# A change to a kernel

A Trainium2 kernel in Tile. Each change is traced through the code before it is run; then its result is given, and at the end why.

## The inputs

From the reference program:

~~~python
D_MODEL = 2048
BATCH = 1
SEQ = 256
DEPTH = 1
CTX_LEN = 256
GRID_W = 64
MIX = D_MODEL
N_GROUPS = 4
GROUP = MIX // N_GROUPS
CHUNK = 64
EPS = 1e-6
GLA_HEADS = 4
GLA_DV = GROUP // GLA_HEADS
GLA_DK = GLA_DV // 2
GLA_LR = 16
GLA_TAU = 16.0
GDN_HEADS = 4
GDN_DK = GROUP // GDN_HEADS
GDN_DV = GDN_DK
CONV_W = 3
RW_HEAD = 64
RW_HEADS = GROUP // RW_HEAD
RW_DECAY_LR = 32
RW_A_LR = 32
RW_GATE_LR = 96
RW_DECAY_SCALE = math.exp(-0.5)
RW_GN_EPS = 64e-5
FFN = -(-(8 * D_MODEL) // (3 * 256)) * 256
PROJ_WIDTHS = (
    GLA_HEADS * GLA_DK, GLA_HEADS * GLA_DK, GROUP, GROUP, GLA_LR,
    3 * GROUP, GROUP, 2 * GDN_HEADS, 2 * GDN_HEADS,
    GROUP, GROUP, GROUP,
    3 * GROUP, RW_DECAY_LR + RW_A_LR, RW_GATE_LR,
)
PROJ = sum(PROJ_WIDTHS)
kernel_name = 'hybrid_parallel_groups_flow_block'
_first_inputs = setup_inputs
_narrow_inputs = setup_inputs
~~~

The reference program's inputs, by name, type and shape:

~~~text
x: float32 [1, 256, 2048]
c: float32 [1, 2048]
ctx: float32 [1, 256, 2048]
c_ctx: float32 [2048]
ada_w: float32 [1, 2048, 12288]
ada_b: float32 [1, 12288]
norm1_g: float32 [1, 2048]
norm2_g: float32 [1, 2048]
w_in: float32 [1, 2048, 6848]
w_out: float32 [1, 2048, 2048]
gla_a_up: float32 [1, 2, 16, 256]
gla_a_b: float32 [1, 2, 256]
gla_norm_g: float32 [1, 128]
gdn_conv: float32 [1, 3, 1536]
gdn_a_log: float32 [1, 2, 4]
gdn_dt_bias: float32 [1, 2, 4]
gdn_norm_g: float32 [1, 128]
sc_conv: float32 [1, 3, 512]
rw_mu_rkv: float32 [1, 2, 1536]
rw_mu_wa: float32 [1, 2, 64]
rw_w0: float32 [1, 2, 512]
rw_w2: float32 [1, 2, 32, 512]
rw_a0: float32 [1, 2, 512]
rw_a2: float32 [1, 2, 32, 512]
rw_g2: float32 [1, 96, 512]
rw_kk: float32 [1, 512]
rw_ka: float32 [1, 512]
rw_rk: float32 [1, 8, 64]
rw_gn_w: float32 [1, 512]
rw_gn_b: float32 [1, 512]
ffn_w_gu: float32 [1, 2048, 11264]
ffn_w_down: float32 [1, 5632, 2048]
final_g: float32 [2048]
~~~

## The kernel

This version passes the check below. Parts that the changes do not touch are left out, as marked.

~~~python
import math
from contextlib import ExitStack
import numpy as np
import concourse.bass as bass
import concourse.tile as tile
from concourse import mybir
from concourse._compat import with_exitstack
F32 = mybir.dt.float32
F32R = mybir.dt.float32r
AF = mybir.ActivationFunctionType
ALU = mybir.AluOpType
PSUM = bass.MemoryType.PSUM
DRAM = bass.MemoryType.DRAM
P = 128
D = 2048
KT = D // P
T = 256
# ... lines 18 to 122 left out
    first = a[:, :, 0:2].transpose(3, 1, 0, 2, 4).reshape(KT * P, KT * 2 * P)
# ... lines 124 to 133 left out
def block_kernel(ctx: ExitStack, tc: tile.TileContext, x, cx, ada_first, ada_later, ada_b, w_in, w_early, w_out,
                 w_gu, w_down, final_g, consts, params, small, out):
    nc = tc.nc
    V, A, G, TE = nc.vector, nc.scalar, nc.gpsimd, nc.tensor
# ... lines 138 to 142 left out
    def mk(pool, shape, tag, bufs=None, dt=F32):
        pool = sub.get(tag[:3], pool) if pool is sub.get("mx") else pool
        return pool.tile(list(shape), dt, tag=tag, name=nm(tag), bufs=bufs)
    def act(o, i, f, scale=1.0, bias=0.0):
        return A.activation(o, i, f, bias=bias, scale=scale)
    def acopy(o, i, scale=None):
        if scale is None:
            A.activation(o, i, AF.Copy)
        else:
            A.activation(o, i, AF.Copy, scale=scale)
    def tt(o, a, b, op, e=None):
        (e or V).tensor_tensor(out=o, in0=a, in1=b, op=op)
    def ts(o, a, s1, op0, s2=None, op1=None, e=None):
        if s2 is None:
            (e or V).tensor_scalar(out=o, in0=a, scalar1=s1, scalar2=None, op0=op0)
        else:
            (e or V).tensor_scalar(out=o, in0=a, scalar1=s1, scalar2=s2, op0=op0, op1=op1)
    def stt(o, a, s, b, op0, op1, e=None):
        (e or V).scalar_tensor_tensor(out=o, in0=a, scalar=s, in1=b, op0=op0, op1=op1)
    def mm(o, l, r, start=True, stop=True):
        return TE.matmul(o, l, r, start=start, stop=stop)
    def bcast(ap, axis, n):
        a = ap.unsqueeze(axis)
        shp = list(a.shape)
        shp[axis] = n
        return a.to_broadcast(shp)
    MUL, ADD, SUB, MIN, MAX = ALU.mult, ALU.add, ALU.subtract, ALU.min, ALU.max
    keep = ctx.enter_context(tc.tile_pool(name="keep", bufs=1))
# ... lines 171 to 173 left out
    ident = mk(keep, [P, P], "ident")
    ones = mk(keep, [P, P], "ones")
# ... lines 176 to 183 left out
    def pc(name, i=0, n=1, lo=0, hi=P):
        return par[lo:hi, POFF[name] + i:POFF[name] + i + n]
# ... lines 186 to 191 left out
    def split(raw, who, pool=None):
# ... lines 193 to 202 left out
    def logsig(o, zin, tmp, lo=0, hi=P, bias=0.0, badd=None):
        act(tmp, zin, AF.Abs, bias=bias)
        act(tmp, tmp, AF.Exp, scale=-1.0)
# ... lines 206 to 211 left out
    def rsqrt(o, i, scale, eps):
        act(o, i, AF.Ln, scale=scale, bias=cst[eps])
        act(o, o, AF.Exp, scale=-0.5)
    gate_dram = mk(dram, [1, D], "gated")
    def ada_pieces(ci, bank_of, tmp):
# ... lines 217 to 228 left out
        def finish():
            ps = st["ps"]
            row = wraw()
            if ci == 2:
                G.memset(row, 0.0)
                for g in range(4):
                    nc.sync.dma_start(row[32 * g:32 * g + 1, :], ada_b[0:1, ci * D + g * 512: ci * D + (g + 1) * 512])
                tt(row, ps, row, ADD)
                for g in range(4):
                    nc.sync.dma_start(gate_dram[0:1, g * 512:(g + 1) * 512], row[32 * g:32 * g + 1, :])
                return
            acopy(row, ps)
            pt = bank_of([P, 4, 4, 32])
            for b in range(4):
                TE.transpose(pt[:, b].rearrange("p a c -> p (a c)"), row[:, b * P:(b + 1) * P], ident)
            t = modB if ci == 3 else modA
            tt(t[:, 2, :].rearrange("p (g b) -> p g b", b=4), pt[:, :, :, 0].rearrange("p b g -> p g b"),
               pc("adab", ci * 16, 16).rearrange("p (g b) -> p g b", b=4), ADD)
            if ci == 4:
                stt(t[:, 2, :], t[:, 2, :], 1.0, pc("n2g", 0, 16), ADD, MUL)
# ... lines 249 to 252 left out
        A.activation(junk, src, AF.Square, accum_out=ss)
# ... lines 254 to 263 left out
    kp = mix.enter_context(tc.tile_pool(name="kp", bufs=1, reuse_waits="tile"))
    C = mk(kp, [P, NCONST - P], "consts")
    sw = mk(kp, [P, 3072], "sw")
# ... lines 267 to 269 left out
    onesbd, istack = cc("onesbd"), cc("istack", 64)
    strict = [cc("strict0", 64), cc("strict1", 64)]
    caus = [cc("caus0"), cc("caus1")]
    dlm = [cc("dl0"), cc("dl1")]
# ... lines 274 to 278 left out
    class Ring:
# ... lines 280 to 286 left out
        def next(self):
            self.i += 1
            return self.t[self.i % len(self.t)]
    bd = [Ring(kp, f"bd{i}_", [P, 4, 2, 64], 1) for i in range(4)]
# ... lines 291 to 299 left out
    with ExitStack() as st:
        s0 = st.enter_context(tc.tile_pool(name="s0", bufs=1))
        ps0 = st.enter_context(tc.tile_pool(name="ps0", bufs=1, space=PSUM))
# ... lines 303 to 322 left out
        def turn(xs, k2):
            pt = mk(ps0, [P, 2, T], "pt", 1)
# ... lines 325 to 329 left out
        with tc.tile_pool(name="s1", bufs=1, reuse_waits="tile") as s1:
# ... lines 331 to 333 left out
        s2 = st.enter_context(tc.tile_pool(name="s2", bufs=1, reuse_waits="tile"))
        acc = [mk(ps0, [P, 2, T], f"acc{i}") for i in range((NE + 1) // 2)]
        done = [open_bank(t.rearrange("p a b -> p (a b)")) for t in acc]
        def first_vectors(kt):
# ... lines 338 to 349 left out
            pm = mk(ps0, [P, 2, 2], "pt", 1)
# ... lines 351 to 369 left out
        for kt in range(KT):
# ... lines 371 to 411 left out
    with mix:
# ... lines 413 to 428 left out
        def put_state(key, t):
            SD[key] = mk(dram, [P, P], "sd_" + "_".join(map(str, key)))
            A.dma_start(SD[key], t)
        def get_state(key, tag):
            t = mk(mx, [P, P], tag, 2)
            nc.sync.dma_start(t, SD[key])
            return t
        pb = mix.enter_context(tc.tile_pool(name="pb", bufs=1, space=PSUM))
        mx = mix.enter_context(tc.tile_pool(name="mx", bufs=1, reuse_waits="tile"))
        sub["mx"] = mx
        cur = ["b"]
        def PB(shape, tag="e"):
            tag = tag if tag == "big" else tag + cur[0]
            return mk(pb, shape, tag, 2 if tag in ("big", "ea") else 1)
# ... lines 443 to 452 left out
        def load_nT():
# ... lines 454 to 463 left out
            for kt in range(KT):
# ... lines 465 to 469 left out
                pt = PB([P, T], "big")
# ... lines 471 to 501 left out
        def t1(tag, bufs=1):
            return mk(mx, [P, T], tag, bufs)
# ... lines 504 to 509 left out
        def fetch(name, i, tag, bufs=1, s=1):
            t = t1(tag, bufs)
            if (s, name, i) in XR:
                nc.sync.dma_start(t, XR[s, name, i])
            else:
                G.tensor_copy(t, HAND[name])
            return t
        def sigmoid(o):
            act(o, o, AF.Exp, scale=-1.0)
            act(o, o, AF.Ln, bias=cst["one"])
            act(o, o, AF.Exp, scale=-1.0)
        def silu_to(o, z, tag):
            tmp = t1(tag, 1)
# ... lines 523 to 534 stand in the diff
                acopy(dq[sl], nL[sl, :, sl])
            dg = mk(mx, [P, 4, 16], iv + "D", 1)
            ts(dg, dq[:, :, 0:16], even, MUL)
            stt(dg, dq[:, :, 16:32], odd, dg, MUL, ADD)
            dx = mk(mx, [P, 4, 15], iv + "d", 1)
            for low, us in groups.items():
                us_ = slice(us[0], us[-1] + 1)
                a, b = (dg[:, us_, 0:15], dg[:, us_, 14::-1]) if low else (dg[:, us_, 1:16], dg[:, us_, 15:0:-1])
                ts(dx[:, us_], b, lo8, MUL)
                stt(dx[:, us_], a, hi8, dx[:, us_], MUL, ADD)
            sel = mk(mx, [P, 4, 8, 15], iv + "R", 1)
            tt(sel, bcast(dx, 2, 8), row8.unsqueeze(1).unsqueeze(3).to_broadcast([P, 4, 8, 15]), MUL)
            pr = PB([P, 480])
# ... lines 548 to 554 stand in the diff
            for st in range(15):
                n = i = 15 - st
# ... lines 557 to 564 stand in the diff
                   blk16.unsqueeze(1).unsqueeze(3).to_broadcast([P, len(us), 8, 16]), MUL)
            nxt = iv + "XT", 1 if len(levels) == 2 and rhs is not None else 2
            XT = mk(mx, [P, 4, P], *nxt)
            pt = PB([P, 4, P], "l")
            for c in range(4):
                TE.transpose(pt[:, c], X[:, c], ident)
            acopy(XT, pt)
            for b in levels:
                last = b == levels[-1]
                Lo = mk(mx, [P, 4, P], iv + "L", 1)
                tt(Lo, nL, bcast(lev[b], 1, 4), MUL)
                if last and rhs is not None:
                    pa = PB([P, 4, w], "l")
                    for c in range(4):
                        mm(pa[:, c], X[:, c], rhs[:, c])
                    a = mk(mx, [P, 4, P], iv + "W", 1)
# ... lines 581 to 587 left out
                    for c in range(4):
                        mm(pa[:, c], X[:, c], g[:, c, :w])
                    acopy(out, pa)
                    return
                pv = PB([P, 4, P], "l")
                for c in range(4):
                    mm(pv[:, c], Lo[:, c], XT[:, c])
                W = mk(mx, [P, 4, P], iv + "W", 1)
                tt(W, pv, idb, ADD)
                px = PB([P, 4, P], "l")
                for c in range(4):
# ... lines 599 to 605 stand in the diff
                    acopy(XTn, pxt)
                    XT = XTn
                acopy(Xn, px)
                X = Xn
            return X
        def smalls(sm):
            cur[0] = "b"
            smd = []
            for d in range(2):
                t = mk(mx, [P, T], f"smd{d}", 2)
                G.memset(t, 0.0)
                smd.append(t)
            V.tensor_copy(smd[0][0:16], sm[0:16])
            for d in range(2):
                t = smd[d]
                ts(t[64:128], sm[64:128], om_mus[64:128, d:d + 1], MUL)
# ... lines 622 to 648 left out
            for c in range(2):
                pt = PB([P, 3, P])
# ... lines 651 to 653 left out
            cum = mk(mx, [P, 2, 4, 2], "gcum", 2)
            beta = mk(mx, [P, 2, 4, 2], "gbeta", 2)
# ... lines 656 to 670 left out
            kes = mk(mx, [P, 2, 4, 2], "gkes", 2)
            tt(kes, end, cum, SUB)
            act(kes, kes, AF.Exp)
            dec = mk(mx, [P, 2, 4, 2], "gdec", 2)
            act(dec, end, AF.Exp)
            nbe = mk(mx, [P, 2, 4, 2], "gnbe", 2)
            act(nbe, cum, AF.Exp)
            nb = mk(mx, [P, 2, 4, 2], "gnb", 2)
# ... lines 679 to 692 left out
        def shift(o, src, col_i, d):
            acopy(o, src, scale=om_mu[:, col_i:col_i + 1])
            mu = pc("mu", col_i)
            if d == 0:
                stt(o[:, 1:], src[:, :T - 1], mu, o[:, 1:], MUL, ADD)
            else:
                stt(o[:, :T - 1], src[:, 1:], mu, o[:, :T - 1], MUL, ADD)
        def c64(ap):
            return ap.rearrange("p (c t) -> p c t", t=64)
        def halves(dst, src, eng):
            for hh in range(2):
                sl = slice(64 * hh, 64 * hh + 64)
                if eng is A:
                    acopy(dst[sl, :, hh, :], src[sl])
                elif eng is G:
# ... lines 708 to 713 stand in the diff
                A.dma_start(Y[i], y)
                return
# ... lines 716 to 732 stand in the diff
                mm(pn, onesbd, sq)
                ri = sq
                rsqrt(ri, pn, 1.0, "eps")
                kk = t1("rw_kk")
# ... lines 737 to 785 stand in the diff
                plv = pl.rearrange("p c (q j) -> p (c q) j", q=2)
                for hh in range(2):
# ... lines 788 to 818 stand in the diff
                for hh in range(2):
                    sl = slice(64 * hh, 64 * hh + 64)
                    tt(KH[sl, :, hh, :], pka[sl, :, 0:64], ka[sl, :, 0:64], ADD)
                if s == 1:
                    Ah = mk(mx, [P, 4, 64], "rw_Ah", 1)
                    tt(Ah, pka[:, :, 64:P], ka[:, :, 64:P], ADD)
                pe = PB([P, 4, w], "l")
                for c in range(4):
                    mm(pe[:, c], kt_[:, c], F[:, c, :w])
                for hh in range(2):
                    sl = slice(64 * hh, 64 * hh + 64)
# ... lines 830 to 839 stand in the diff
                    if n < 3 or s == 0:
                        mm(pS, f2(KH[:, c]), vt[:, c], True, S is None)
                        if S is not None:
                            mm(pS, f2(EB[:, c]), S, False, True)
                    if s == 1:
                        mm(po, vt[:, c], Ah[:, c], True, False)
# ... lines 846 to 876 stand in the diff
                stt(o[:, 1:], z[:, :T - 1], taps[0], o[:, 1:], MUL, ADD)
                stt(o[:, :T - 1], z[:, 1:], taps[2], o[:, :T - 1], MUL, ADD)
            else:
                ov, zv = c64(o), c64(z)
# ... lines 881 to 887 stand in the diff
                o = t1(tag, 1)
                silu_to(o, t, "gd_silu")
                return o
            def l2(t, scale):
                sq = t1("gd_sq", 1)
                act(sq, t, AF.Square)
                pn = PB([P, T])
                mm(pn, ones, sq)
                rsqrt(sq, pn, 1.0, "eps")
                if scale == 1.0:
# ... lines 898 to 1017 stand in the diff
            if s == 1:
                v = mk(mx, [P, 4, 2, 64], "gd_tok", 2)
                for hh in range(2):
                    acopy(v[:, :, hh, :], c64(pvs[hh]))
                q = raw["q"]
                bd = []
                for tag in ("gd_Fb", "gd_Fg"):
                    t = mk(mx, [P, 4, 2, P], tag, 1)
                    G.memset(t, 0.0)
                    tv = t.rearrange("p (u c) h j -> p u c (h j)", u=2)
                    bd += [tv[:, u].rearrange("p c (x h j) -> p (c x) h j", x=2, h=2) for u in range(2)]
                QB, KI, KE, AB = bd
                y = mk(mx, [P, 4, 2, 64], "gd_qe", 1)
                pt = PB([P, 4, P])
                for c in range(4):
                    TE.transpose(pt[:, c], v[:, c].rearrange("p a b -> p (a b)"), ident)
            else:
                v = mk(mx, [P, 2, 2, P], "gd_tok", 2)
                for hh in range(2):
                    acopy(v[:, :, hh, :], pvs[hh].rearrange("p (c t) -> p c t", t=P))
                pt = PB([P, 4, P])
# ... lines 1039 to 1045 stand in the diff
                w0 = 2048 + d * 256 + p * P
                mm(pz, sw[:, w0:w0 + P], sm["smd"][0])
                f, tmp = t1("gd_k"), t1("gd_silu")
                b = pc("ab", d * 2 + p)
                logsig(f, pz, tmp, bias=b, badd=b)
                cum = tmp
                runsum(cum, f, d, z64 if s == 1 else ones[:, 0:1].to_broadcast([P, T]))
                if s == 0:
                    e16 = mk(mx, [P, 1], "gd_e", 2)
                    ts(e16, cum[:, T - 1:T] if d == 0 else cum[:, 0:1], 1.0 / 16, MUL)
                    ke = f
                    act(ke, cum, AF.Exp, scale=-1.0 / 16, bias=e16)
                    tt(ke, ke, k, MUL)
                    pt = PB([P, 2, P])
                    for c in range(2):
                        TE.transpose(pt[:, c], ke[:, c * P:(c + 1) * P], ident)
                    kt_ = mk(mx, [P, 4, P], "gd_dl", 2)
                    acopy(kt_[:, :2], pt)
                    pS = PB([P, 2, P])
# ... lines 1065 to 1067 left out
                    S = mk(mx, [P, P], f"gd_S{d}", 2)
# ... lines 1069 to 1091 left out
                pt = PB([P, 4, P])
                for c in range(4):
                    TE.transpose(pt[:, c], KE[:, c].rearrange("p a b -> p (a b)"), ident)
                kt_ = mk(mx, [P, 4, P], "gd_dl", 2)
                acopy(kt_, pt)
                S = get_state(("gl", p, d), f"gd_S{d}")
                for n, c in enumerate((0, 1, 2, 3) if d == 0 else (3, 2, 1, 0)):
                    pc_ = PB([P, 2, P], "l")
# ... lines 1100 to 1103 left out
                    if n < 3:
                        Sn = mk(mx, [P, P], f"gd_S{d}", 2)
                        stt(Sn, S, last[:, c:c + 1], pc_[:, 1], MUL, ADD)
                        S = Sn
                    yc = y[:, c].rearrange("p h j -> p (h j)")
# ... lines 1109 to 1115 left out
            sq = mk(mx, [P, 512], "gd_tok", 2)
            act(sq, f4(y), AF.Square)
            pn = PB([P, 512], "l")
            mm(pn, ones, sq)
            rsqrt(sq, pn, 1.0 / P, "eps")
            stt(f4(y), f4(y), pc("glag"), sq, MUL, MUL)
            for hh in range(2):
                zg = t1("gd_q")
                silu_to(zg, raw["r"][hh](), "gd_v")
                yo = t1("y_o", 2)
                tt(c64(yo), y[:, :, hh, :], c64(zg), MUL)
                put_y(2 * p + hh, yo)
        def short_conv(t, nHL):
            cc_ = t1("xs", 2)
            acopy(cc_, pcol(nHL, "c_c", t))
            pr = t1("xs", 2)
# ... lines 1132 to 1153 stand in the diff
                raw.update(q=fetch("g_q", p, "gd_rq"),
                           r=[lambda hh=hh: fetch("g_r", 2 * p + hh, ("gd_rv", "gd_c")[hh]) for hh in range(2)])
            gla(p, s, raw, sms[s])
        def park(names, s=1):
            for n, i in names:
                spill(nHL, n, i, s)
        rws = ExitStack()
        for key, name, stack in (("gd_", "gd", mix), ("ivb", "ivb", mix), ("iva", "iva", rws), ("rw_", "rw", rws)):
            sub[key] = stack.enter_context(tc.tile_pool(name=name, bufs=1, reuse_waits="tile"))
        dkv = ("d_k", "d_v")
# ... lines 1164 to 1166 left out
        first = {n: fetch(n, 0, t, b, 0) for n, t, b in
                 (("r_k", "rw_kraw", 2), ("r_v", "rw_vraw", 2), ("d_k", "gd_rk", 1), ("d_v", "gd_rv", 1))}
        hand.close()
        rings = rws.enter_context(tc.tile_pool(name="rings", bufs=1, reuse_waits="tile"))
        bdLM = Ring(rings, "bdLM", [P, 4, 2, 2, 64], 2)
        bdKh = Ring(rings, "bdKh", [P, 4, 2, 64], 1)
        bdE = Ring(rings, "bdE", [P, 4, 2, 64], 1)
# ... lines 1174 to 1176 left out
        rg = None
        for tok in ORDER:
            st, _, ofs = tok.partition(":")
            with tc.high_priority(offset=int(ofs)) if ofs else ExitStack():
                c, low = int(st[-1]), st[:2].lower()
# ... lines 1182 to 1188 left out
                elif low == "xx":
                    if c == 0:
                        nHL = load_nT()
                        smx = t1("rgate")
                        acopy(smx, proj(nHL, ("small", 0)))
                    else:
                        sms[1] = smalls(smx)
                        prg = pcol(nHL, "r_g", 0)
                        rg, tmp = t1("rgate"), t1("gd_k")
                        logsig(rg, prg, tmp)
                        act(rg, rg, AF.Exp)
                elif low == "ff":
                    for f in feed:
                        f()
                    del feed[:]
# ... lines 1204 to 1215 stand in the diff
        for j in range(2):
            nc.sync.dma_start(h1[:, j], x[j * P:(j + 1) * P, :])
        g2 = mk(yp, [P, D], "g2")
        gate_bc(0, g2)
        for i in (12, 13, 14, 15, 4, 5, 6):
            yr = mk(yp, [P, T], "yr", 3)
            nc.sync.dma_start(yr, Y[i])
            acopy(yH[i], yr)
            tt(yL[i], yr, yH[i].bitcast(F32), SUB)
        ss = [mk(yp, [P, 4], f"ss{j}", 1) for j in range(2)]
# ... lines 1226 to 1243 left out
        cur[0] = "a"
# ... lines 1245 to 1257 left out
        cur[0] = "b"
        rB = mk(yp, [P, T], "yr", 3)
        acopy(rB, token_scale(ss, "l", lambda: mk(yp, [P, T], "yr", 3)))
        cur[0] = "a"
        for k2 in range(KT // 2):
            pt = PB([P, 2, T], ("big", "l", "big", "e", "e")[k2 % 5])
# ... lines 1264 to 1280 left out
    ps2 = ctx.enter_context(tc.tile_pool(name="ps2", bufs=1, space=PSUM, reuse_waits="tile"))
# ... lines 1282 to 1286 left out
        kt, q = divmod(i, 4)
        raw = mk(narrow[0], [P, 512], "wraw", narrow[3])
# ... lines 1289 to 1295 left out
    for f in range(FT):
# ... lines 1297 to 1300 left out
        pg = [mk(ps2, [P, 2, T], "acc", 8) for _ in range(2)]
# ... lines 1302 to 1333 left out
        sl = slice(q * 512, (q + 1) * 512)
# ... lines 1335 to 1338 left out
    for b in range(4):
        sl = slice(b * 512, (b + 1) * 512)
        acc = [mk(ps2, [P, 512], "acc", 8) for _ in range(2)]
        kept = []
        for k2 in range(FT // 2):
# ... lines 1344 to 1351 left out
            for j, (k2, wh, wl) in [(j, w) for j in range(2) for w in kept] if len(kept) == 4 else \
                    [(j, (k2, wh, wl)) for j in range(2)] if not tail else ():
                for k in range(2):
                    kt, cs = 2 * k2 + k, slice(k * 512, (k + 1) * 512)
# ... lines 1356 to 1364 left out
        V.tensor_reduce(out=r, in_=ss[j], axis=mybir.AxisListType.X, op=ADD)
# ... lines 1366 to 1398 left out
~~~

## The check

Each version is built for the chip and then run in the instruction-level simulator with its race detector on. The run must end, and the outputs must be finite and agree with the reference within bounds. A version can fail by a data race, a semaphore race, a deadlock, NaN or inf, wrong values, a read of memory that it has not written, or a refusal by the build. The simulator fills memory that was never written with NaN and refuses most reads of bytes that still belong to an earlier tile. Tile gives a tile its slot at its first write; tiles of one tag take their slots in the order in which the code first writes them, while other ready work may be reordered; a deadlock over slots is found when the kernel is built.

## Change 1, to the kernel above

~~~diff
--- before.py
+++ after.py
@@ -523,12 +523,14 @@
             ts(tmp, z, -87.0, MAX)
             sigmoid(tmp)
             tt(o, z, tmp, MUL)
-        def inverse(nL, levels, lowers, rhs=None, out=None, w=P):
-            iv = "iv" + cur[0]
-            idb = bcast(ident, 1, 4)
+        def unit_groups(lowers):
             groups = {}
             for u, low in enumerate(lowers):
                 groups.setdefault(low, []).append(u)
+            return groups
+        def small_inverses(nL, lowers):
+            iv = "iv" + cur[0]
+            groups = unit_groups(lowers)
             dq = mk(mx, [P, 4, 32], iv + "Q", 1)
             for q in range(4):
                 sl = slice(32 * q, 32 * q + 32)
@@ -548,7 +550,7 @@
             mm(pr, ones16, sel.rearrange("p u i j -> p (u i j)"))
             bc_ = mk(mx, [P, 4, 8, 15], iv + "C", 1)
             acopy(bc_.rearrange("p u i j -> p (u i j)"), pr)
-            Xc = mk(mx, [P, 4, 16], iv + "Xc", 1)
+            Xc = mk(mx, [P, 4, 16], iv + "Xc", 2)
             for low, us in groups.items():
                 G.tensor_copy(Xc[:, us[0]:us[-1] + 1], bcast(id16 if low else id16r, 1, len(us)))
             w_ = mk(mx, [P, 4, 16], iv + "w", 1)
@@ -557,8 +559,12 @@
                 e = bc_[:, :, st, 0:n] if i >= 8 else bc_[:, :, i, 14:14 - n:-1]
                 tt(w_[:, :, 0:n], e, Xc[:, :, i:i + 1].to_broadcast([P, 4, n]), MUL)
                 tt(Xc[:, :, 0:n], Xc[:, :, 0:n], w_[:, :, 0:n], ADD)
+            return Xc
+        def inverse(nL, Xc, levels, lowers, rhs=None, out=None, w=P):
+            iv = "iv" + cur[0]
+            idb = bcast(ident, 1, 4)
             X = mk(mx, [P, 4, P], iv + "X", 2)
-            for low, us in groups.items():
+            for low, us in unit_groups(lowers).items():
                 us_ = slice(us[0], us[-1] + 1)
                 tt(X[:, us_].rearrange("p u (b c) -> p u b c", c=16),
                    bcast(Xc[:, us_] if low else Xc[:, us_, ::-1], 2, 8),
@@ -599,7 +605,7 @@
                     mm(px[:, c], W[:, c], X[:, c])
                 Xn = mk(mx, [P, 4, P], iv + "X", 2)
                 if not last and (rhs is None or b != levels[-2]):
-                    pxt = PB([P, 4, P], "big")
+                    pxt = PB([P, 4, P])
                     for c in range(4):
                         mm(pxt[:, c], X[:, c], W[:, c])
                     XTn = mk(mx, [P, 4, P], *nxt)
@@ -708,6 +714,16 @@
                     ts(dst[sl, :, hh, :], src[sl], 1.0, MUL, e=G)
                 else:
                     V.tensor_copy(dst[sl, :, hh, :], src[sl])
+        rest = dict(a=None, b=None)
+        def in_parts(stream, front, mid, back):
+            front()
+            finish(stream)
+            mid()
+            rest[stream] = back
+        def finish(stream):
+            if rest[stream]:
+                rest[stream]()
+                rest[stream] = None
         yt = []
         def put_y(i, y):
             if not yt:
@@ -716,17 +732,14 @@
             acopy(yt[0][i], y)
             tt(yt[1][i], y, yt[0][i].bitcast(F32), SUB)
         def rwkv(p, s, raw, sm):
-            cur[0] = "a"
-            kraw, vraw = raw["k"], raw["v"]
-            if s == 1:
-                rraw = raw["r"]
-                bonus = t1("rw_bonus", 1)
-                y = t1("rw_y")
-            for d in range(2):
+            com = {}
+            def front(d, v):
+                cur[0] = "a"
+                if d == 0:
+                    com.update(raw())
                 cu, a = rw_gates(p, d, sm)
-                k, v = t1("rw_k"), t1("rw_v")
-                shift(k, kraw, d * 12 + 4 + p, d)
-                shift(v, vraw, d * 12 + 8 + p, d)
+                k = t1("rw_k")
+                shift(k, com["k"], d * 12 + 4 + p, d)
                 sq = t1("rw_sq")
                 act(sq, k, AF.Square, scale=pc("kk", p))
                 pn = PB([P, T])
@@ -737,49 +750,26 @@
                 stt(kk, k, pc("kk", p), ri, MUL, MUL)
                 km = ri
                 ts(km, a, pc("ka", p), MUL, om_ka[:, p:p + 1], ADD, e=G)
-                kp_ = t1("rw_kp")
+                kp_ = v["kp"] = t1("rw_kp")
                 tt(kp_, k, km, MUL)
                 akk = t1("rw_akk")
                 tt(akk, a, kk, MUL, e=G)
-                ep = mk(mx, [P, 4, 65], "rw_ep", 1)
+                ep = v["ep"] = mk(mx, [P, 4, 65], "rw_ep", 1)
                 lo = 1 if d == 0 else 0
                 V.memset(ep[:, :, (0 if d == 0 else 64):(1 if d == 0 else 65)], math.exp(RW_M))
                 act(ep[:, :, lo:lo + 64], c64(cu), AF.Exp, scale=-RW_S, bias=cst["m"])
                 em = t1("rw_em")
                 act(em, cu, AF.Exp, scale=RW_S, bias=cst["nm"])
-                dcol = mk(mx, [P, 4], "rw_dcol", 4)
+                dcol = v["dcol"] = mk(mx, [P, 4], "rw_dcol", 4)
                 ts(dcol, ep[:, :, 64 if d == 0 else 0], math.exp(-RW_M), MUL)
-                KK, NB, KB, VB, LM, KH, EB = (r.next() for r in (*bd, bdLM, bdKh, bdE))
+                KK, LM = bd[0].next(), bdLM.next()
+                v.update(KK=KK, LM=LM)
                 for hh in range(2):
                     sl = slice(64 * hh, 64 * hh + 64)
                     tt(KK[sl, :, hh, :], c64(kk)[sl], ep[sl, :, 1 - lo:65 - lo], MUL)
-                BK = mk(mx, [P, 4, 2, 64], "rw_BK", 1)
+                BK = v["BK"] = mk(mx, [P, 4, 2, 64], "rw_BK", 1)
                 stt(BK[:, :, 0, :], c64(akk), -1.0, c64(em), MUL, MUL)
                 tt(BK[:, :, 1, :], c64(kp_), c64(em), MUL)
-                halves(NB, BK[:, :, 0, :], V)
-                halves(KB, BK[:, :, 1, :], V)
-                halves(VB, c64(v), A)
-                if s == 1:
-                    r = t1("rw_r")
-                    shift(r, rraw, d * 12 + p, d)
-                    IR = mk(mx, [P, 4, 2, 64], "rw_IR", 1)
-                    G.tensor_copy(IR[:, :, 0, :], bcast(istack, 1, 4))
-                    tt(IR[:, :, 1, :], c64(r), ep[:, :, lo:lo + 64], MUL)
-                    rk = t1("rw_sq")
-                    stt(rk, r, pc("rk", p), kp_, MUL, MUL)
-                    pr = PB([P, T])
-                    mm(pr, onesbd, rk)
-                    if d == 0:
-                        tt(bonus, pr, v, MUL)
-                    else:
-                        tt(rk, pr, v, MUL)
-                        tt(bonus, bonus, rk, ADD, e=G)
-                f2 = lambda ap: ap.rearrange("p a b -> p (a b)")
-                pv = PB([P, 4, P])
-                for c in range(4):
-                    TE.transpose(pv[:, c], f2(VB[:, c]), ident)
-                vt = mk(mx, [P, 4, P], "rw_vt", 2)
-                acopy(vt, pv)
                 pl = PB([P, 4, P])
                 for c in range(4):
                     mm(pl[:, c], f2(KK[:, c]), f2(BK[:, c]))
@@ -788,31 +778,67 @@
                     sl = slice(64 * hh, 64 * hh + 64)
                     tt(LM[sl, :, :, hh, :].rearrange("p c q j -> p (c q) j"), plv[sl],
                        bcast(strict[d][sl], 1, 8), MUL)
-                nL = LM[:, :, 0].rearrange("p c h j -> p c (h j)")
+                v["nL"] = LM[:, :, 0].rearrange("p c h j -> p c (h j)")
+                v["Xc"] = small_inverses(v["nL"], [d == 0] * 4)
+            def mid(d, v):
+                cur[0] = "a"
+                lo = 1 if d == 0 else 0
+                KK, BK = v["KK"], v["BK"]
+                NB, KB, VB = (r.next() for r in bd[1:])
+                vv = t1("rw_v")
+                shift(vv, com["v"], d * 12 + 8 + p, d)
+                halves(NB, BK[:, :, 0, :], V)
+                halves(KB, BK[:, :, 1, :], V)
+                halves(VB, c64(vv), A)
+                if s == 1:
+                    r = t1("rw_r")
+                    shift(r, com["r"], d * 12 + p, d)
+                    IR = v["IR"] = mk(mx, [P, 4, 2, 64], "rw_IR", 1)
+                    G.tensor_copy(IR[:, :, 0, :], bcast(istack, 1, 4))
+                    tt(IR[:, :, 1, :], c64(r), v["ep"][:, :, lo:lo + 64], MUL)
+                    rk = t1("rw_sq")
+                    stt(rk, r, pc("rk", p), v["kp"], MUL, MUL)
+                    pr = PB([P, T])
+                    mm(pr, onesbd, rk)
+                    if d == 0:
+                        com["bonus"] = t1("rw_bonus")
+                        tt(com["bonus"], pr, vv, MUL)
+                    else:
+                        tt(rk, pr, vv, MUL)
+                        tt(com["bonus"], com["bonus"], rk, ADD, e=G)
+                pv = PB([P, 4, P])
+                for c in range(4):
+                    TE.transpose(pv[:, c], f2(VB[:, c]), ident)
+                v["vt"] = mk(mx, [P, 4, P], "rw_vt", 1)
+                acopy(v["vt"], pv)
                 pk = PB([P, 4, P])
                 for c in range(4):
                     TE.transpose(pk[:, c], f2(KK[:, c]), ident)
-                kt_ = mk(mx, [P, 4, P], "rw_kt", 2)
-                acopy(kt_, pk)
-                w = P if s == 1 else 64
-                def turned(t, tag):
-                    pt, o = PB([P, 4, P]), mk(mx, [P, 4, P], tag, 2 if tag == "rw_na" else 1)
+                v["kt"] = mk(mx, [P, 4, P], "rw_kt", 1)
+                acopy(v["kt"], pk)
+                for t, tag in ((NB, "rw_na"), (KB, "rw_ka")):
+                    pt, o = PB([P, 4, P]), mk(mx, [P, 4, P], tag, 1)
                     for c in range(4):
                         if s == 1:
-                            mm(pt[:, c], f2(t[:, c]), f2(IR[:, c]))
+                            mm(pt[:, c], f2(t[:, c]), f2(v["IR"][:, c]))
                         else:
                             TE.transpose(pt[:, c], f2(t[:, c]), ident)
                     if s == 1:
                         tt(o, pt, bcast(caus[d], 1, 4), MUL)
-                        return o
-                    for hh in range(2):
-                        sl = slice(64 * hh, 64 * hh + 64)
-                        acopy(o[sl, :, :64], pt[sl, :, sl])
-                    return o
-                na = turned(NB, "rw_na")
-                ka = turned(KB, "rw_ka")
+                    else:
+                        for hh in range(2):
+                            sl = slice(64 * hh, 64 * hh + 64)
+                            acopy(o[sl, :, :64], pt[sl, :, sl])
+                    v[tag] = o
+            def back(d, v):
+                cur[0] = "a"
+                w = P if s == 1 else 64
+                LM, na, ka, kt_, vt = v["LM"], v["rw_na"], v["rw_ka"], v["kt"], v["vt"]
+                KH, EB = bdKh.next(), bdE.next()
+                if s == 1 and d == 0:
+                    com["y"] = t1("rw_y")
                 F = mk(mx, [P, 4, P], "rw_F", 1)
-                inverse(nL, (16, 32), [d == 0] * 4, na[:, :, :w], F[:, :, :w], w)
+                inverse(v["nL"], v["Xc"], (16, 32), [d == 0] * 4, na[:, :, :w], F[:, :, :w], w)
                 pka = PB([P, 4, w], "l")
                 for c in range(4):
                     mm(pka[:, c], LM[:, c, 1].rearrange("p h j -> p (h j)"), F[:, c, :w])
@@ -830,10 +856,10 @@
                     tt(EB[sl, :, hh, :], pe[sl, :, 0:64], bcast(istack[sl], 1, 4), ADD)
                 if s == 1:
                     Q = mk(mx, [P, 4, 64], "rw_Q", 1)
-                    tt(Q, pe[:, :, 64:P], IR[:, :, 1, :], ADD)
+                    tt(Q, pe[:, :, 64:P], v["IR"][:, :, 1, :], ADD)
                 S = get_state(("rw", p, d), f"rw_S{d}") if s == 1 else None
                 order = (0, 1, 2, 3) if d == 0 else (3, 2, 1, 0)
-                yc = c64(y) if s == 1 else None
+                yc = c64(com["y"]) if s == 1 else None
                 for n, c in enumerate(order):
                     pc_ = PB([P, 64 + P], "l")
                     po, pS = pc_[:, :64], pc_[:, 64:]
@@ -846,31 +872,38 @@
                         mm(po, S, Q[:, c], False, True)
                     if n < 3 or s == 0:
                         S = mk(mx, [P, P], f"rw_S{d}", 2)
-                        ts(S, pS, dcol[:, c:c + 1], MUL)
+                        ts(S, pS, v["dcol"][:, c:c + 1], MUL)
                     if s == 1 and d == 0:
                         acopy(yc[:, c], po)
                     elif s == 1:
                         tt(yc[:, c], yc[:, c], po, ADD)
                 if s == 0:
                     put_state(("rw", p, d), S)
-            if s == 0:
-                return
-            pm = PB([P, T], "l")
-            mm(pm, onesbd, y)
-            stt(y, pm, -1.0 / 64, y, MUL, ADD)
-            q = t1("rw_sq")
-            act(q, y, AF.Square)
-            pm = PB([P, T], "l")
-            mm(pm, onesbd, q)
-            rsqrt(q, pm, 1.0 / 64, "gneps")
-            tt(y, y, q, MUL)
-            ts(y, y, pc("gnw", p), MUL, pc("gnb", p), ADD)
-            tt(y, y, bonus, ADD, e=G)
-            pg = PB([P, T], "l")
-            mm(pg, sw[:, 2560 + p * P:2560 + (p + 1) * P], raw["g"])
-            yo = t1("y_o", 2)
-            tt(yo, y, pg, MUL)
-            put_y(12 + p, yo)
+                elif d == 1:
+                    finale()
+            def finale():
+                y = com["y"]
+                pm = PB([P, T], "l")
+                mm(pm, onesbd, y)
+                stt(y, pm, -1.0 / 64, y, MUL, ADD)
+                q = t1("rw_q2")
+                act(q, y, AF.Square)
+                pm = PB([P, T], "l")
+                mm(pm, onesbd, q)
+                rsqrt(q, pm, 1.0 / 64, "gneps")
+                tt(y, y, q, MUL)
+                ts(y, y, pc("gnw", p), MUL, pc("gnb", p), ADD)
+                tt(y, y, com["bonus"], ADD, e=G)
+                pg = PB([P, T], "l")
+                mm(pg, sw[:, 2560 + p * P:2560 + (p + 1) * P], com["g"])
+                yo = t1("y_o", 2)
+                tt(yo, y, pg, MUL)
+                put_y(12 + p, yo)
+            def f2(ap):
+                return ap.rearrange("p a b -> p (a b)")
+            for d in range(2):
+                v = {}
+                in_parts("a", *(lambda part=part, d=d, v=v: part(d, v) for part in (front, mid, back)))
         def conv(o, z, taps, s):
             acopy(o, z, scale=taps[1])
             if s == 0:
@@ -881,7 +914,8 @@
                 stt(ov[:, :, 1:], zv[:, :, :63], taps[0], ov[:, :, 1:], MUL, ADD)
                 stt(ov[:, :, :63], zv[:, :, 1:], taps[2], ov[:, :, :63], MUL, ADD)
         def gdn(h, s, raw, sm):
-            cur[0] = "b"
+            com = {}
+            lowers = [True, True, False, False]
             def cvs(ps, ti, tag):
                 t = t1("gd_c", 1)
                 conv(t, ps, [pc("conv", tap * 12 + ti * 4 + h) for tap in range(3)], s)
@@ -898,120 +932,141 @@
                     tt(t, t, sq, MUL)
                 else:
                     stt(t, t, scale, sq, MUL, MUL)
-            k = cvs(raw["k"], 1, "gd_k")
-            v = cvs(raw["v"], 2, "gd_v")
-            l2(k, 1.0)
-            if s == 1:
-                q = cvs(raw["q"], 0, "gd_q")
+            def decays():
+                pbc = PB([P, 2, T])
+                for d in range(2):
+                    r = d * 4 + h
+                    mm(pbc[:, d], ident[:, 32 + r:33 + r].to_broadcast([P, P]), sm["smd"][d])
+                return pbc
+            def front():
+                cur[0] = "b"
+                com.update(raw())
+                k = cvs(com["k"], 1, "gd_k")
+                v = cvs(com["v"], 2, "gd_v")
+                l2(k, 1.0)
+                tok = mk(mx, [P, 4, P], "gd_tok", 2)
+                pt = PB([P, 4, P])
+                for c in range(2):
+                    TE.transpose(pt[:, c], k[:, c * P:(c + 1) * P], ident)
+                    TE.transpose(pt[:, 2 + c], v[:, c * P:(c + 1) * P], ident)
+                acopy(tok, pt)
+                pk = PB([P, 2, P])
+                for c in range(2):
+                    sl = slice(c * P, (c + 1) * P)
+                    mm(pk[:, c], k[:, sl], k[:, sl])
+                kk = mk(mx, [P, 2, P], "gd_kk", 1)
+                V.tensor_copy(kk, pk)
+                pbc = decays()
+                dl = mk(mx, [P, 4, P], "gd_dl", 2)
+                for d in range(2):
+                    for c in range(2):
+                        cs = sm["cum"][:, d, h, c:c + 1]
+                        V.scalar_tensor_tensor(out=dl[:, d * 2 + c], in0=pbc[:, d, c * P:(c + 1) * P], scalar=cs,
+                                               in1=dlm[d], op0=SUB, op1=SUB)
+                act(dl, dl, AF.Exp, scale=-1.0)
+                for d in range(2):
+                    for c in range(2):
+                        u = d * 2 + c
+                        stt(dl[:, u], kk[:, c], sm["nb"][:, d, h, c:c + 1], dl[:, u], MUL, MUL)
+                com.update(kn=k, tok=tok, nL=dl, Xc=small_inverses(dl, lowers))
+            def mid():
+                cur[0] = "b"
+                tok = com["tok"]
+                R = com["R"] = mk(mx, [P, 4, 2, P], "gd_R", 1)
+                for d in range(2):
+                    for c in range(2):
+                        u = d * 2 + c
+                        ts(R[:, u, 0], tok[:, c], sm["kes"][:, d, h, c:c + 1], MUL, e=G)
+                if s == 0:
+                    return
+                k = com["kn"]
+                q = cvs(com["q"], 0, "gd_q")
                 l2(q, P ** -0.5)
-            tok = mk(mx, [P, 4, P], "gd_tok", 2)
-            pt = PB([P, 4, P])
-            for c in range(2):
-                TE.transpose(pt[:, c], k[:, c * P:(c + 1) * P], ident)
-                TE.transpose(pt[:, 2 + c], v[:, c * P:(c + 1) * P], ident)
-            acopy(tok, pt)
-            pk = PB([P, 4, P])
-            for c in range(2):
-                sl = slice(c * P, (c + 1) * P)
-                mm(pk[:, c], k[:, sl], k[:, sl])
-                if s == 1:
-                    mm(pk[:, 2 + c], k[:, sl], q[:, sl])
-            kq = mk(mx, [P, 4, P], "gd_kq", 1)
-            nq = 4 if s == 1 else 2
-            V.tensor_copy(kq[:, :nq], pk[:, :nq])
-            pbc = PB([P, 2, T])
-            for d in range(2):
-                r = d * 4 + h
-                mm(pbc[:, d], ident[:, 32 + r:33 + r].to_broadcast([P, P]), sm["smd"][d])
-            dl = mk(mx, [P, 4, P], "gd_dl", 2)
-            R = mk(mx, [P, 4, 2, P], "gd_R", 1)
-            for d in range(2):
+                pk = PB([P, 2, P])
                 for c in range(2):
-                    cs = sm["cum"][:, d, h, c:c + 1]
-                    V.scalar_tensor_tensor(out=dl[:, d * 2 + c], in0=pbc[:, d, c * P:(c + 1) * P], scalar=cs,
-                                           in1=dlm[d], op0=SUB, op1=SUB)
-            act(dl, dl, AF.Exp, scale=-1.0)
-            if s == 1:
+                    sl = slice(c * P, (c + 1) * P)
+                    mm(pk[:, c], k[:, sl], q[:, sl])
+                kq = mk(mx, [P, 2, P], "gd_kq", 1)
+                V.tensor_copy(kq, pk)
+                pbc = decays()
                 for d in range(2):
                     for c in range(2):
                         cs = sm["cum"][:, d, h, c:c + 1]
                         stt(R[:, d * 2 + c, 1], pbc[:, d, c * P:(c + 1) * P], cs, atm[d], SUB, ADD)
                 act(R[:, :, 1], R[:, :, 1], AF.Exp)
-                qe = mk(mx, [P, 2, T], "gd_qe", 1)
+                qe = com["qe"] = mk(mx, [P, 2, T], "gd_qe", 1)
                 act(qe, pbc, AF.Exp)
                 tt(qe, qe, bcast(q, 1, 2), MUL, e=G)
-            nL = dl
-            w = 2 * P if s == 1 else P
-            for d in range(2):
-                for c in range(2):
-                    u = d * 2 + c
-                    stt(nL[:, u], kq[:, c], sm["nb"][:, d, h, c:c + 1], dl[:, u], MUL, MUL)
-                    ts(R[:, u, 0], tok[:, c], sm["kes"][:, d, h, c:c + 1], MUL, e=G)
+                for d in range(2):
+                    tt(R[:, 2 * d:2 * d + 2, 1], kq, R[:, 2 * d:2 * d + 2, 1], MUL)
+            def back():
+                cur[0] = "b"
+                tok, R = com["tok"], com["R"]
+                w = 2 * P if s == 1 else P
+                X = inverse(com["nL"], com["Xc"], (16, 32, 64), lowers)
+                Fb = mk(mx, [P, 4, 2, P], "gd_Fb", 1)
+                Fg = mk(mx, [P, 4, 2, P], "gd_Fg", 1)
+                EQ = mk(mx, [P, 4, 2, P], "gd_R", 1)
+                for d in range(2):
+                    pf = PB([P, 2, 2, P], "l")
+                    for c in range(2):
+                        u = d * 2 + c
+                        mm(pf[:, c].rearrange("p a b -> p (a b)")[:, :w], X[:, u],
+                           R[:, u].rearrange("p a b -> p (a b)")[:, :w])
+                    for c in range(2):
+                        u = d * 2 + c
+                        src = pf[:, c].rearrange("p a b -> p (a b)")[:, :w]
+                        acopy(Fb[:, u].rearrange("p a b -> p (a b)")[:, :w], src, scale=sm["beta"][:, d, h, c:c + 1])
+                        ts(Fg[:, u].rearrange("p a b -> p (a b)")[:, :w], src, sm["nbe"][:, d, h, c:c + 1], MUL)
+                    pe = PB([P, 2, 2, P])
+                    for c in range(2):
+                        u = d * 2 + c
+                        mm(pe[:, c].rearrange("p a b -> p (a b)")[:, :w], tok[:, c],
+                           Fg[:, u].rearrange("p a b -> p (a b)")[:, :w])
+                    for c in range(2):
+                        u = d * 2 + c
+                        stt(EQ[:, u, 0], ident, sm["dec"][:, d, h, c:c + 1], pe[:, c, 0], MUL, ADD)
+                        if s == 1:
+                            tt(EQ[:, u, 1], pe[:, c, 1], com["qe"][:, d, c * P:(c + 1) * P], ADD)
                 if s == 1:
-                    tt(R[:, 2 * d:2 * d + 2, 1], kq[:, 2:4], R[:, 2 * d:2 * d + 2, 1], MUL)
-            X = inverse(nL, (16, 32, 64), [True, True, False, False])
-            Fb = mk(mx, [P, 4, 2, P], "gd_Fb", 1)
-            Fg = mk(mx, [P, 4, 2, P], "gd_Fg", 1)
-            EQ = mk(mx, [P, 4, 2, P], "gd_R", 1)
-            for d in range(2):
-                pf = PB([P, 2, 2, P], "l")
-                for c in range(2):
-                    u = d * 2 + c
-                    mm(pf[:, c].rearrange("p a b -> p (a b)")[:, :w], X[:, u],
-                       R[:, u].rearrange("p a b -> p (a b)")[:, :w])
-                for c in range(2):
-                    u = d * 2 + c
-                    src = pf[:, c].rearrange("p a b -> p (a b)")[:, :w]
-                    acopy(Fb[:, u].rearrange("p a b -> p (a b)")[:, :w], src, scale=sm["beta"][:, d, h, c:c + 1])
-                    ts(Fg[:, u].rearrange("p a b -> p (a b)")[:, :w], src, sm["nbe"][:, d, h, c:c + 1], MUL)
-                pe = PB([P, 2, 2, P], "big")
-                for c in range(2):
-                    u = d * 2 + c
-                    mm(pe[:, c].rearrange("p a b -> p (a b)")[:, :w], tok[:, c],
-                       Fg[:, u].rearrange("p a b -> p (a b)")[:, :w])
-                for c in range(2):
-                    u = d * 2 + c
-                    stt(EQ[:, u, 0], ident, sm["dec"][:, d, h, c:c + 1], pe[:, c, 0], MUL, ADD)
-                    if s == 1:
-                        tt(EQ[:, u, 1], pe[:, c, 1], qe[:, d, c * P:(c + 1) * P], ADD)
-            if s == 1:
-                y = mk(mx, [P, 2, P], "gd_y", 1)
-            for d in range(2):
-                S = get_state(("gd", h, d), f"gd_S{d}") if s == 1 else None
-                for n, c in enumerate((0, 1) if d == 0 else (1, 0)):
-                    u = d * 2 + c
-                    pc_ = PB([P, 2, P], "l")
-                    go = s == 0 or n == 0
-                    if go:
-                        mm(pc_[:, 1], Fb[:, u, 0], tok[:, 2 + c], True, S is None)
-                        if S is not None:
-                            mm(pc_[:, 1], EQ[:, u, 0], S, False, True)
-                    if s == 1:
-                        mm(pc_[:, 0], tok[:, 2 + c], Fb[:, u, 1], True, False)
-                        mm(pc_[:, 0], S, EQ[:, u, 1], False, True)
-                    if go:
-                        S = mk(mx, [P, P], f"gd_S{d}", 2)
-                        acopy(S, pc_[:, 1])
-                    if s == 1 and d == 0:
-                        V.tensor_copy(y[:, c], pc_[:, 0])
-                    elif s == 1:
-                        tt(y[:, c], y[:, c], pc_[:, 0], ADD)
+                    y = mk(mx, [P, 2, P], "gd_y", 1)
+                for d in range(2):
+                    S = get_state(("gd", h, d), f"gd_S{d}") if s == 1 else None
+                    for n, c in enumerate((0, 1) if d == 0 else (1, 0)):
+                        u = d * 2 + c
+                        pc_ = PB([P, 2, P], "l")
+                        go = s == 0 or n == 0
+                        if go:
+                            mm(pc_[:, 1], Fb[:, u, 0], tok[:, 2 + c], True, S is None)
+                            if S is not None:
+                                mm(pc_[:, 1], EQ[:, u, 0], S, False, True)
+                        if s == 1:
+                            mm(pc_[:, 0], tok[:, 2 + c], Fb[:, u, 1], True, False)
+                            mm(pc_[:, 0], S, EQ[:, u, 1], False, True)
+                        if go:
+                            S = mk(mx, [P, P], f"gd_S{d}", 2)
+                            acopy(S, pc_[:, 1])
+                        if s == 1 and d == 0:
+                            V.tensor_copy(y[:, c], pc_[:, 0])
+                        elif s == 1:
+                            tt(y[:, c], y[:, c], pc_[:, 0], ADD)
+                    if s == 0:
+                        put_state(("gd", h, d), S)
                 if s == 0:
-                    put_state(("gd", h, d), S)
-            if s == 0:
-                return
-            y = y.rearrange("p c t -> p (c t)")
-            sq = t1("gd_sq", 1)
-            act(sq, y, AF.Square)
-            pn = PB([P, T], "l")
-            mm(pn, ones, sq)
-            rsqrt(sq, pn, 1.0 / P, "eps")
-            stt(y, y, pc("gdng"), sq, MUL, MUL)
-            zg = t1("gd_q")
-            silu_to(zg, raw["z"](), "gd_silu")
-            yo = t1("y_o", 2)
-            tt(yo, y, zg, MUL)
-            put_y(4 + h, yo)
+                    return
+                y = y.rearrange("p c t -> p (c t)")
+                sq = t1("gd_sq", 1)
+                act(sq, y, AF.Square)
+                pn = PB([P, T], "l")
+                mm(pn, ones, sq)
+                rsqrt(sq, pn, 1.0 / P, "eps")
+                stt(y, y, pc("gdng"), sq, MUL, MUL)
+                zg = t1("gd_q")
+                silu_to(zg, com["z"](), "gd_silu")
+                yo = t1("y_o", 2)
+                tt(yo, y, zg, MUL)
+                put_y(4 + h, yo)
+            in_parts("b", front, mid, back)
         def gla(p, s, raw, sm):
             cur[0] = "b"
             k, pvs = raw["k"], raw["v"]
@@ -1039,7 +1094,7 @@
                 for c in range(2):
                     for hh in range(2):
                         TE.transpose(pt[:, c * 2 + hh], v[:, c, hh], ident)
-            vt = mk(mx, [P, 4, P], "gd_kq", 1)
+            vt = mk(mx, [P, 4, P], "gd_vt", 1)
             V.tensor_copy(vt, pt)
             for d in range(2):
                 pz = PB([P, T])
@@ -1132,22 +1187,27 @@
             tt(pr, pcol(nHL, "c_h", t), cc_, MUL)
             o = cc_
             conv(o, pr, [pc("scconv", tap * 4 + t) for tap in range(3)], 1)
-            yo = t1("y_o", 2)
+            yo = t1("sc_y", 2)
             tt(yo, pcol(nHL, "c_b", t), o, MUL)
             put_y(8 + t, yo)
         def rw(p, s):
-            raw = (dict(k=first["r_k"], v=first["r_v"]) if p + s == 0 else
-                   dict(k=fetch("r_k", p, "rw_kraw", 2, s), v=fetch("r_v", p, "rw_vraw", 2, s)))
-            if s == 1:
-                raw.update(r=fetch("r_r", p, "rw_rraw", 1), g=rg)
+            def raw():
+                got = (dict(k=first["r_k"], v=first["r_v"]) if p + s == 0 else
+                       dict(k=fetch("r_k", p, "rw_kraw", 2, s), v=fetch("r_v", p, "rw_vraw", 2, s)))
+                if s == 1:
+                    got.update(r=fetch("r_r", p, "rw_rraw", 1), g=rg)
+                return got
             rwkv(p, s, raw, sms[s])
         def gd(h, s):
-            raw = (dict(k=first["d_k"], v=first["d_v"]) if h + s == 0 else
-                   dict(k=fetch("d_k", h, "gd_rk", 1, s), v=fetch("d_v", h, "gd_rv", 1, s)))
-            if s == 1:
-                raw.update(q=fetch("d_q", h, "gd_rq"), z=lambda: fetch("d_z", h, "gd_rk"))
+            def raw():
+                got = (dict(k=first["d_k"], v=first["d_v"]) if h + s == 0 else
+                       dict(k=fetch("d_k", h, "gd_rk", 1, s), v=fetch("d_v", h, "gd_rv", 1, s)))
+                if s == 1:
+                    got.update(q=fetch("d_q", h, "gd_rq"), z=lambda: fetch("d_z", h, "gd_rk"))
+                return got
             gdn(h, s, raw, sms[s])
         def gl(p, s):
+            finish("b")
             raw = dict(k=fetch("g_k", p, "gd_rk", 1, s),
                        v=[fetch("g_v", 2 * p + hh, ("gd_rv", "gd_c")[hh], 1, s) for hh in range(2)])
             if s == 1:
@@ -1204,12 +1264,15 @@
                 elif low == "sc":
                     short_conv(c, nHL)
                 elif low == "yy":
+                    finish("a")
+                    finish("b")
                     rws.close()
                     yp = mix.enter_context(tc.tile_pool(name="yp", bufs=1, reuse_waits="tile"))
                     yH, yL = ([mk(yp, [P, T], f"y{n}{i}", 1, F32R) for i in range(16)] for n in "HL")
                     yt += [yH, yL]
                 else:
                     dict(gd=gd, rw=rw, gl=gl)[low](c, s)
+        finish("b")
         nscope.close()
         post = ctx.enter_context(tc.tile_pool(name="post", bufs=1, side="right", reuse_waits="tile"))
         h1 = mk(post, [P, 2, D], "h1")
~~~

### Trace

**Step 1. The hunks, in order.**
- `inverse` splits into `unit_groups`, `small_inverses` (returns `Xc`) and `inverse(nL, Xc, ...)`. Tag `iv?Xc` goes from 1 to 2 slots.
- `pxt` moves from PSUM tag "big" to "e"+stream.
- `rest`, `in_parts`, `finish` are new: front(new), back(previous), mid(new), then back(new) is stored.
- `rwkv` becomes front/mid/back/finale. `rw_vt`, `rw_kt`, `rw_na` drop from 2 slots to 1; `rw_q2` is new.
- `gdn` becomes front/mid/back. `gd_kk` is new, `gd_kq` halves, `decays()` is called once in front and once in mid, and `pe` moves to "eb".
- `gla` uses `gd_vt` instead of `gd_kq`; `short_conv` uses `sc_y`.
- `rw` and `gd` make `raw` a function; `gl`, "yy" and the end of the loop call `finish`.

**Step 2. Delayed Python names.** Could a stored back see a later item's `d`, `v` or `com`? The lambda binds `part=part, d=d, v=v`, a fresh `v = {}` is made per direction, and `com = {}` per call. `f2` and `finale` are defined before the loop that calls `in_parts`. `raw()` runs at the top of front, inside the token that formerly fetched, so `first` and `rg` have the same values as before. The inner `finish` in `ada_pieces` is local to that function.

**Step 3. `Xc` across the overlap.** Code order for stream a: front(0) writes Xc0; mid(0); front(1) writes Xc1; back(0) reads Xc0; mid(1); front(2) needs Xc0's slot; back(1). By front(2), back(0) stands earlier in the code. Two slots serve every trip, and stream b has its own tag `ivbXc`. The scratch tags Q, D, d, R, C and w end inside `small_inverses`.

**Step 4. rwkv tiles that live until back.**
- `LM` comes from `bdLM`, a ring of two: front(1) writes the other member while back(0) reads the first.
- `dcol` has 4 slots, with at most two live.
- `vt`, `kt`, `rw_na`, `rw_ka` and `IR` are written in mid(N) and read in back(N). The next writer is mid(N+1), after `finish(stream)`. One slot is therefore enough despite the cuts.
- `KK`, `BK`, `ep` and `kp` are read last in mid(N); front(N+1) follows mid(N). `KK` is read by the `pk` transposes there.
- `KH` and `EB` are taken and used inside back.

Zero blocks of the rings are still untouched, since only `sl, :, hh` blocks are written.

**Step 5. bonus, y and the finale.** Does the next item's front overwrite something that finale needs? back(d=1) of p runs after front(d=0) of p+1. `rw_bonus` is next allocated in mid(d=0) of p+1, and `rw_y` in its back(d=0); both are later. The old temporary `rw_sq` is now `rw_q2`. `rw_rraw` has one slot, filled in front(d=0) of p+1, after the last read in mid(d=1) of p. `rw_kraw` and `rw_vraw` have two slots, and `com["v"]` is last read in mid(d=1).

**Step 6. gdn tiles.**
- `gd_tok` and `gd_dl` (nL) live from front to back with two slots: item 0 in one, item 1 in the other, and item 2's front comes after back(0).
- `gd_R` and `gd_qe` are made in mid, read in back, and made for the next gdn item in mid after the finish; in between, back makes `EQ` in `gd_R` (step 7).
- `gd_k` (`kn`) is last read in mid.
- `gd_rk`: front(N+1) fetches k and convolves it, then back(N) fetches z into the same tag. k's last read stands before z's write, so no cycle results.
- `gd_q` alternates q(N), zg(N), q(N+1), each dead before the next.

The xx branch's `t1("gd_k")` follows the pending item's mid, so it collides with nothing pending.

**Step 7. EQ against R with `pe` on a single bank.** `EQ` uses `gd_R`, one slot, while `R` is still read by `pf` of d=1. EQ's first write therefore waits for the d=1 `pf` matmuls. Could `pe` of d=0 in "eb" block those? `pf` uses "lb"; its second tile needs only the first one's readers, `Fb` and `Fg` of d=0. None of them needs `pe`. After `pf`(1), EQ(0) reads `pe`(0), and only then does `pe`(1) take the bank. TensorE order pf0, pe0, pf1, pe1 also completes. A wait exists there but no cycle.

**Step 8. Other PSUM.** `pxt` in "eb" is one 2 KiB tile (4·128·4 B), copied by `acopy(XTn, pxt)` before another "e" tile; `px` and `pv` use "lb". Stream a with levels (16, 32) skips `pxt`, because b=16 equals `levels[-2]`. `decays()` is [P,2,256] fp32, exactly one bank; front's copy is read before the next "eb" tile, and mid makes a new one after `kq` is copied. The Trainium skill limits a matmul's output to one bank; the new `pk` [P,2,P] fills half. Its two products each start and stop alone in separate columns, so clearing the bank's bits loses no sum.

**Step 9. Values and legality.** In mid, `R[:, 2d:2d+2, 1]` and `kq` are both [P,2,128]. `R[:, u, 0]` is written for both streams of s. At s=0 only columns up to `w`=128 are read. No G instruction gains a PSUM operand: `qe` multiplies SBUF by SBUF, and the bonus add takes `rk` from SBUF.

**Step 10. Pending work at the edges.** At "yy", `finish("a")` and `finish("b")` precede `rws.close()` and `yt += ...`, so rows 12 to 15 and gd rows still pending go to `Y` before the later reads of `Y[i]`. Row 7 is not reloaded; its token must follow "yy", and the last `finish("b")` precedes `nscope.close()`. `gl` finishes b before touching gd tags. States: back of (p,0,d) calls `put_state` before any back of (p,1,d), since each stream finishes in order. `smalls` values such as `gcum` and `gnb` have two slots, covering s=0 and s=1.

**Step 11. Space.** In `rw`: −3·2048 + 1024. `iva` and `ivb`: +256 each. `gd`: −1024 + 1024 + 2048. `mx`: +2048 for `sc_y`. While `rws` is open the net is −512 bytes. After "yy" the growth is 4352 bytes over the old state with `yp` in place of `rws`; that total cannot be formed from the printed lines. The interiors of `smalls`, `load_nT` and `pcol` are also left out.

**Step 12. Weighing.** No cycle, stale read or overwritten value follows from the printed lines. The riskiest new access is back(N)'s read of `Xc`, `LM`, `tok` and `nL` after front(N+1) has written the same tags; the two slots, with `finish(stream)` before `mid()`, close it. What remains is unseen space after "yy" and hidden helpers. The forecast is a pass.

Verdict before the run: it passes the check (chance of passing: 77 in 100).

### Result

The version passed the check.

## Why change 1 passed

A near version produced NaN or inf:

~~~text
NonfiniteError: Yd_221_1405 has 32768 nan elements, 100%
~~~

From that version to this one:

~~~diff
--- before.py
+++ after.py
@@ -1266,4 +1266,5 @@
                 elif low == "yy":
                     finish("a")
+                    finish("b")
                     rws.close()
                     yp = mix.enter_context(tc.tile_pool(name="yp", bufs=1, reuse_waits="tile"))
~~~

The pass turns on when a postponed `gdn` back reaches `put_y`. The code decides it: `put_y` tests `if not yt:`, sending the row to DRAM with `A.dma_start(Y[i], y)` before the "yy" branch, and to `yt[0][i]` and `yt[1][i]` after `yt += [yH, yL]`. Later `for i in (12, 13, 14, 15, 4, 5, 6):` loads each row with `nc.sync.dma_start(yr, Y[i])`, whatever put it where.

`in_parts` leaves the last back in `rest`, so a `gd` item written before "yy" can still be pending there. `finish("b")` in that branch runs it while `yt` is empty, so its row reaches `Y`.

The near version lacks only that line. The pending back then runs after `yt` is filled and writes the resident tiles, while the reload still fetches a `Y` row that nothing wrote. The message fits: 32768 elements is 128 × 256, one whole [P, T] row, NaN in 100%, and the simulator fills unwritten memory with NaN. That `Yd_221_1405` is `Y[6]` is likely, since row 7 is not reloaded; the allocation of `Y` and `ORDER` are left out. The final `finish("b")` comes too late to help.

On a chip. No chip run of this version is shown, and a pass in the simulator leaves that open.

The trace in hindsight. The forecast was right. Step 10 decided it: `finish("a")` and `finish("b")` come before `yt += ...`, so pending rows go to `Y` before the reads of `Y[i]`. The recount of step 11 agrees: −6144 + 1024 + 512 + 2048 + 2048 = −512 bytes, and 256 + 2048 + 2048 = 4352 after "yy". Step 10's order of tokens, including row 7 after "yy", rested on the left-out `ORDER`. Step 12 ranked the two-slot tags as riskiest, though the near version broke at the flush. The result settles the open doubts about space after "yy" and the hidden helpers, for the simulator.

To carry over. When a change postpones part of a work item, check each later switch of state that the postponed part consults, here `yt` in `put_y`, and confirm that every stream is flushed before the switch if a later reader assumes the old destination.
